# A change to a kernel

A Trainium2 kernel in raw Bass. Each change is traced through the code before it is run; then its result is given, and at the end why.

## The inputs

From the reference program:

~~~python
D_MODEL = 1024
BATCH = 1
SEQ = 256
DEPTH = 1
GRID_W = 64
CTX_LEN = 256
HEAD_DIM = 64
ROPE_THETA = 10000.0
NORM_EPS = 1e-6
Q_BLOCK = 128
DIFF_HEADS = 4
DIFF_V_DIM = 2 * HEAD_DIM
DIFF_WIDTH = DIFF_HEADS * DIFF_V_DIM
GQA_Q_HEADS = 8
GQA_KV_HEADS = 2
GQA_GROUP = GQA_Q_HEADS // GQA_KV_HEADS
GQA_WIDTH = GQA_Q_HEADS * HEAD_DIM
MIX_WIDTH = DIFF_WIDTH + GQA_WIDTH
GQA_KV_WIDTH = GQA_KV_HEADS * HEAD_DIM
IN_COLS = 3 * DIFF_WIDTH + GQA_WIDTH + 2 * GQA_KV_WIDTH
_IN_SPLITS = (DIFF_WIDTH, 2 * DIFF_WIDTH, 3 * DIFF_WIDTH,
              3 * DIFF_WIDTH + GQA_WIDTH, 3 * DIFF_WIDTH + GQA_WIDTH + GQA_KV_WIDTH)
PEER_HEADS = 8
PEER_N_KEYS = 128
PEER_N_EXPERTS = PEER_N_KEYS * PEER_N_KEYS
PEER_QUERY_DIM = 256
PEER_HALF = PEER_QUERY_DIM // 2
PEER_TOPK = 16
PEER_CHUNK = 128
DEPTH_2 = 2
MIX_WIDTH_2 = D_MODEL
FOURIER_WIDTH = MIX_WIDTH_2 // 2
N_HEADS = (MIX_WIDTH_2 - FOURIER_WIDTH) // HEAD_DIM
N_KV_HEADS = 2
KV_GROUP = N_HEADS // N_KV_HEADS
BLOCK = 128
def setup_inputs(seed=0):
    out = dict(first_inputs(seed))
    for name, value in second_inputs(seed + 1).items():
        if name != "x":
            out[name + "_2"] = value
    return out
def setup_inputs(seed=0):
    import zlib
    import numpy as np
    out = dict(_drawn_inputs(seed))
    spreads = {}
    factors = {'norm1_g': 8.0,
     'norm2_g': 8.0,
     'diff_lq1': 8.0,
     'diff_lq2': 3.224,
     'diff_subln_g': 7.713,
     'gqa_q_norm_g': 8.0,
     'gqa_k_norm_g': 8.0,
     'peer_wq': 3.511,
     'peer_subkeys': 3.488,
     'peer_u': 3.946,
     'peer_v': 3.521,
     'norm1_2': 3.694,
     'b_fourier_2': 3.774,
     'q_norm_2': 8.0,
     'k_norm_2': 8.0,
     'sink_2': 8.0,
     'g_fourier_out_2': 6.167,
     'g_attn_out_2': 5.327,
     'norm2_2': 5.524,
     'conv_b_2': 5.462}
    for name, (base, spread) in spreads.items():
        noise = np.random.default_rng([zlib.crc32(name.encode()), seed]).standard_normal(out[name].shape)
        drawn = base * np.exp(spread * noise) if base else spread * noise
        out[name] = __import__('jax').numpy.asarray(drawn.astype(out[name].dtype))
    for name, factor in factors.items():
        out[name] = (out[name] * factor).astype(out[name].dtype)
    return out
~~~

## The kernel

This version passes the check below. Parts that the changes do not touch are left out, as marked.

~~~python
from contextlib import ExitStack
import numpy as np
import concourse.bass as bass
from concourse import mybir
F32 = mybir.dt.float32
F32R = mybir.dt.float32r
U32 = mybir.dt.uint32
ALU = mybir.AluOpType
ACT = mybir.ActivationFunctionType
AX = mybir.AxisListType
P = 128
D = 1024
S = 256
NC = S // P
KD = D // P
EPS = 1e-6
HD = 64
# ... lines 18 to 23 left out
NKEY = 128
LAYERS = 2
FF = 2816
FT = FF // P
FW = 512
NEG = -3.0e38
# ... lines 30 to 39 left out
IN_PIECES = (4, 2, 4, 4, 4)
IP = sum(IN_PIECES)
def in_end(b):
# ... lines 43 to 49 stand in the diff
PIECE = 1024
PIECES = 3
SPLIT = [(0, 4), (1, 2), (2, 4), (5, 4), (6, 4)] + [(7 + j, 4) for j in range(UP)] \
    + [(7 + UP + j, min(4, FT - 4 * j)) for j in range(DOWN)]
# ... lines 54 to 59 left out
P_O, P_UP, P_DOWN = slot_end(2), slot_end(6), slot_end(6 + UP)
assert slot_end(5) == P_O + 6
assert PL % PIECES == 0
S_NORM1, S_NORM2 = 0, 8
S_TILES = 16
MIX_TILES = ((0, 0, 0), (0, 1, 5), (1, 0, 2), (1, 1, 5))
NS = 16
GROUP = 4
GROUPS = TOPK // GROUP
STAGES = NC * PH
# ... lines 70 to 76 stand in the diff
    for name, w in widths.items():
        out[name] = (at, w)
        at += w
    return out, at
CO, CW = offsets(CONST)
LO, LW = offsets(LPAR)
# ... lines 83 to 86 left out
TB = 4
# ... lines 88 to 90 left out
class Chain:
    def __init__(self, eng, sem, passed):
        self.eng, self.sem, self.passed, self.base, self.n = eng, sem, passed, 0, 0
    def run(self, ins, settle=False):
        ins.then_inc(self.sem, 1)
        self.n += 1
        self.eng.wait_ge(self.sem, self.base + self.n)
        if settle:
            self.eng.sem_inc(self.passed, 1)
# ... lines 100 to 105 left out
def program(nc, x, ctx, const, lpar, b1w, wq, sk, uv, lw, out):
    with ExitStack() as stack:
        def sb(name, shape, dt=F32):
            return stack.enter_context(nc.sbuf_tensor(name, shape, dt))
        def sem(name):
            return stack.enter_context(nc.semaphore(name))
        ring = sb("ring", [P, RING, SLOT])
        with nc.sbuf_tensor("arena", [P, 82 * 256], F32) as arena, nc.sbuf_tensor("hT", [P, KD, S], F32) as hT, \
                nc.sbuf_tensor("skb", [P, 2 * PH * NKEY], F32) as skb, nc.sbuf_tensor("wqb", [P, KD, 256], F32) as wqb:
            pass
        arena_r = sb("arena_r", [P, 82 * 256], F32R)
        hH = sb("hH", [P, KD, S], F32R)
# ... lines 118 to 120 left out
        xr = sb("xr", [P, NC, D])
        cst = sb("cst", [P, CW])
        lps = sb("lps", [P, LAYERS, LW])
        lp = sb("lp", [P, LW])
# ... lines 125 to 130 left out
        ps = stack.enter_context(nc.psum_tensor("ps", [P, 8, 512], F32))
# ... lines 132 to 139 left out
        def con(name):
            at, w = CO[name]
            return cst[:, at:at + w]
        def lpv(name):
            at, w = LO[name]
            return lp[:, at:at + w]
        ident = con("ident")
        small_at = [0]
        def small(*shape):
            n = int(np.prod(shape))
            a = sm[:, small_at[0]:small_at[0] + n]
            small_at[0] += n
            return a.rearrange("p (a b) -> p a b", a=shape[0]) if len(shape) == 2 else a
# ... lines 153 to 194 left out
        g2b = wqb[:, 0:4, :].rearrange("p a b -> p (a b)")
# ... lines 196 to 198 left out
        urow = area(8, NC, FW)
        qraw2 = area(12, NC, 512)
        kraw2 = area(16, NC, 128)
        qrow2 = area(17, NC, 512)
        krow2 = area(21, NC, 128)
        vrow2 = area(22, NC, 128)
# ... lines 205 to 216 left out
        hL = area(44, KD, S, of=arena_r)
# ... lines 218 to 228 left out
        modc = small(48, 2)
        scA = small(8, 2)
        sc2 = small(8)
        ss = small(32)
        mean = small(32)
        inv = small(32)
        root = small(32)
        tmp = small(32)
        rstd = small(32)
        lam = small(4)
        nmx = small(2, 2)
# ... lines 240 to 245 stand in the diff
        prob = sb("prob", [P, 2, TOPK])
        dots = sb("dots", [P, 2, TOPK])
# ... lines 248 to 261 left out
        const_in, const2_in, x_in, ctx_in, lpar_in, sk_in, wq_in = (sem(n) for n in (
            "const_in", "const2_in", "x_in", "ctx_in", "lpar_in", "sk_in", "wq_in"))
        slot_in = [sem(f"slot_in{i}") for i in range(RING)]
        act_step, dve_step, passed, pool_passed = sem("act_step"), sem("dve_step"), sem("passed"), sem("pool_passed")
        fills = sem("fills")
# ... lines 267 to 269 left out
        sq_done, var_ready, root_done = sem("sq_done"), sem("var_ready"), sem("root_done")
# ... lines 271 to 289 left out
        pair_free = sem("pair_free")
        dots_ready, gelu_done, w_ready = sem("dots_ready"), sem("gelu_done"), sem("w_ready")
# ... lines 292 to 297 stand in the diff
        act_prod, act_hi = sem("act_prod"), sem("act_hi")
        l_sc, l_masked, l_mx, l_exp, l_pt, l_pto, l_pv, l_pvo = (sem(n) for n in (
            "l_sc", "l_masked", "l_mx", "l_exp", "l_pt", "l_pto", "l_pv", "l_pvo"))
        yt_done, yt_out = sem("yt_done"), sem("yt_out")
        l_yf, l_yfo, l_fo, l_oo, l_x = (sem(n) for n in ("l_yf", "l_yfo", "l_fo", "l_oo", "l_x"))
        up_mid, up_conv, silu_done, act_ready = (sem(n) for n in ("up_mid", "up_conv", "silu_done", "act_ready"))
        dn_out, l_par, out_done = sem("dn_out"), sem("l_par"), sem("out_done")
        block = stack.enter_context(nc.Block())
        def slot(n):
            return ring[:, n % RING, :].rearrange("p (k n) -> p k n", k=KD)
# ... lines 308 to 318 left out
        def transposes(pe, g0, tiles, off=0):
# ... lines 320 to 325 left out
        def leave(eng, ops, g0, parity, off=0):
# ... lines 327 to 357 left out
        def first_high(act, *pieces):
            for p in pieces:
# ... lines 360 to 363 left out
                nc.scalar.activation(wHa[p % PIECES], first_raw(p), ACT.Copy).then_inc(a_hi, 1)
# ... lines 365 to 371 left out
        def mod_high(act, *pieces):
            for p in pieces:
# ... lines 374 to 379 left out
                nc.scalar.activation(wHm[p % PIECES], mod_raw(p), ACT.Copy).then_inc(m_hi, 1)
# ... lines 381 to 387 left out
        def row_tiles(rows, n=NC):
# ... lines 389 to 395 left out
        def in_high(act, *pieces):
            for p in pieces:
# ... lines 398 to 402 left out
                nc.scalar.activation(in_buffers(p)[0][p % PIECES], in_raw(p), ACT.Copy).then_inc(in_hi, 1)
        def in_rest(dve, *pieces):
            for p in pieces:
                dve.wait_ge(in_hi, p + 1)
                high, low = in_buffers(p)
# ... lines 408 to 414 left out
        def out_high(act, *pieces):
            for p in pieces:
# ... lines 417 to 420 left out
                nc.scalar.activation(wHo[p % PIECES], out_raw(p), ACT.Copy).then_inc(wo_hi, 1)
# ... lines 422 to 436 left out
        def weight_high(act, l, *pieces):
            for p in pieces:
                j, q = PIECE_AT[p]
                if q == 0:
                    wait_lslot(act, l, j)
                if p >= PIECES:
                    act.wait_ge(piece_used, l * PL + p - PIECES + 1)
                if P_O <= p < P_UP:
                    for kk in range(2):
                        cols_, k = slice(kk * 512, (kk + 1) * 512), 2 * q + kk
                        last = nc.scalar.activation(wH[p % PIECES][:, cols_], piece_raw(p)[:, cols_], ACT.Copy,
                                                    scale=lpv("gmix")[:, k:k + 1])
                    last.then_inc(w_hi, 1)
                    continue
                nc.scalar.activation(wH[p % PIECES], piece_raw(p), ACT.Copy).then_inc(w_hi, 1)
        def weight_rest(dve, l, *pieces):
            for p in pieces:
                dve.wait_ge(w_hi, l * PL + p + 1)
                if P_O <= p < P_UP:
                    for kk in range(2):
                        cols_, k = slice(kk * 512, (kk + 1) * 512), 2 * PIECE_AT[p][1] + kk
                        last = nc.vector.scalar_tensor_tensor(wL[p % PIECES][:, cols_], piece_raw(p)[:, cols_],
                                                              lpv("gmix")[:, k:k + 1],
                                                              wH[p % PIECES][:, cols_].bitcast(F32),
                                                              ALU.mult, ALU.subtract)
                    last.then_inc(w_lo, 1)
# ... lines 463 to 476 stand in the diff
            return dst[:, 4 * half:4 * half + 4, c * P:(c + 1) * P], ps[:, bank, :].rearrange("p (k n) -> p k n", k=4)
        def mix_high(act, l, i):
            dst, src = mix_part(mixH, i)
            act.wait_ge(mix_tile, l * 4 + i + 1)
            nc.scalar.activation(dst, src, ACT.Copy).then_inc(mix_hi, 1)
# ... lines 482 to 487 left out
        def act_pt(act, m):
# ... lines 489 to 491 left out
            nc.scalar.activation(PT[:, m % 2, 0, :], ps[:, 4, :], ACT.Copy).then_inc(pt_act, 1)
        def heads_norm1(dve, V, run, variance, newton, rotate, cos1, sin1, rt, piece):
            dve.wait_ge(sq_done, 2)
# ... lines 495 to 513 left out
        def _(sp):
            head = CO["lam"][0]
            sp.dma_start(cst[:, 0:head], const[:, 0:head]).then_inc(const_in, 16)
            def b1_used(n):
                if n < MOD_A:
                    sp.wait_ge(a_raw, n + 1)
                    sp.wait_ge(a_lo, 2 * (n + 1))
                elif n < MOD_A + IN1:
                    sp.wait_ge(in_lo, in_end(n - MOD_A))
                elif n < OUT_AT:
                    sp.wait_ge(m_lo, 4 * (n - MOD_A - IN1 + 1))
                else:
                    sp.wait_ge(wo_lo, 4 * (n - OUT_AT + 1))
            def l_used(l, j):
                if j == 3:
                    sp.wait_ge(yt_done, l * 4 + 4)
                elif j == 4:
                    sp.wait_ge(l_yf, l * 2 + 2)
                else:
                    sp.wait_ge(w_lo, l * PL + slot_end(j))
            def load_layer(l, j):
# ... lines 535 to 538 left out
                sp.dma_start(ring[:, n % RING, 0:w], src).then_inc(slot_in[n % RING], 16)
            for n in range(B1_SLOTS):
# ... lines 541 to 543 left out
                sp.dma_start(ring[:, n % RING, 0:w], b1w[n, :, 0:w]).then_inc(slot_in[n % RING], 16)
                if n == 1:
                    sp.dma_start(ctxr, ctx.rearrange("(c p) d -> p c d", p=P)).then_inc(ctx_in, 16)
                    sp.dma_start(xr[:, :, :], x.rearrange("(c p) d -> p c d", p=P)).then_inc(x_in, 16)
                if n == MOD_A + 1:
                    sp.dma_start(cst[:, head:CW], const[:, head:CW]).then_inc(const2_in, 16)
            sp.dma_start(lps[:, :, :], lpar.rearrange("l p n -> p l n")).then_inc(lpar_in, 16)
            sp.wait_ge(modcol_done, MOD_A + MOD_B)
            sp.dma_start(wqb[:, :, :], wq[0, :, :].rearrange("p (k n) -> p k n", k=KD)).then_inc(wq_in, 16)
            sp.wait_ge(in_used, IP)
            sp.dma_start(skb[:, :], sk).then_inc(sk_in, 16)
            with sp.Fori(1, PH) as h:
                sp.wait_ge(q_done, h)
                sp.dma_start(wqb[:, :, :], wq[bass.ds(h, 1), :, :].rearrange("a p (k n) -> (a p) k n", k=KD))\
                    .then_inc(wq_in, 16)
            sp.wait_ge(pair_in[NS - 1], 16 * STAGES)
            for j in range(RING):
                sp.wait_ge(pair_free, NS + TOPK * (STAGES - 1) + 2 * j + 2)
                load_layer(0, j)
            with sp.Fori(0, LAYERS - 1) as l:
# ... lines 564 to 566 left out
                for j in range(RING):
                    l_used(l, LSLOTS - RING + j)
                    load_layer(l + 1, j)
# ... lines 570 to 576 stand in the diff
        def _(pool):
            nc.gpsimd.memset(sil2[:, :, 2:4], 0.0).then_inc(fills, 1)
            nc.gpsimd.memset(zero, 0.0).then_inc(fills, 1)
            nc.gpsimd.memset(ones, 1.0).then_inc(fills, 1)
            def gather(n, c, k):
                pool.wait_ge(pair_free, TOPK * n + k + 1)
                pool.sem_inc(pool_passed, 1)
                pool.indirect_dma_start(pairs_at[k], None, uv,
                                        bass.IndirectOffsetOnAxis(ap=ids[:, c, k:k + 1], axis=0))\
                    .then_inc(pair_in[k], 16)
            def stage(n, c):
                pool.wait_ge(ids_ready, n + 1)
                pool.sem_inc(pool_passed, 1)
# ... lines 590 to 593 left out
            pool.sem_inc(pool_passed, 1)
            for k in range(TOPK):
                if k == 4:
                    pool.wait_ge(mod_used, MOD_C)
                    pool.sem_inc(pool_passed, 1)
                gather(0, 0, k)
            stage(1, 1)
# ... lines 601 to 606 stand in the diff
            def mod_rows(i, bank):
                n = i + IN1 + OUT1
                wait_slot(pe, n)
                for k in range(KD):
                    last = nc.tensor.matmul(ps[0:2, bank, :], sil2[:, k, 0:2], slot(n)[:, k, :],
                                            start=(k == 0), stop=(k == KD - 1))
# ... lines 613 to 643 left out
            def norm1_tiles(*tiles):
                for k in tiles:
                    if k >= TB:
                        pe.wait_ge(n1_lo, k - TB + 1)
# ... lines 648 to 650 left out
            pe.wait_ge(fills, 1)
# ... lines 652 to 667 left out
            for p, (b, q) in enumerate(IN_AT):
# ... lines 669 to 682 left out
                for j in IN_CHUNKS[b]:
                    dst = ps[:, IN_BANK[b] + j, 0:w]
                    for kk in range(kp):
                        k, cols_ = q * kp + kk, slice(kk * w, (kk + 1) * w)
                        high, low = whole_high[p % PIECES][:, cols_], whole_low[p % PIECES][:, cols_]
# ... lines 688 to 760 left out
            pe.wait_ge(fills, 3)
# ... lines 762 to 768 left out
            for k in range(KD):
                if k >= TB:
                    pe.wait_ge(o_lo, k - TB + 1)
# ... lines 772 to 799 left out
            def keys(h):
# ... lines 801 to 809 left out
                for c in range(NC):
                    for s in range(2):
                        at = (2 * c + s) * NKEY
# ... lines 813 to 856 left out
            with pe.Fori(0, LAYERS) as l:
# ... lines 858 to 860 left out
                    pe.wait_ge(tile_dve, off + (T_BASE + g) // 2)
                def group(bank, w, lhs, rhs, n):
# ... lines 863 to 876 stand in the diff
                    for dst, ah, al, cols_, first, end in triples:
                        nc.tensor.matmul(dst, ah, wH[p % PIECES][:, cols_], start=first, stop=False, skip_group_check=True)
# ... lines 879 to 882 left out
                def rows_by(p0, w, banks, high, rest, g0=None):
                    kp = PIECE // w
                    for q in range(KD // kp):
                        if g0 is not None:
                            pe.wait_ge(lo_out, l * S_TILES + g0 + (q + 1) * kp)
                        products(p0 + q, [
# ... lines 889 to 896 stand in the diff
                rows_by(6, 512, (4, 5), hH, hL)
                pe.wait_ge(lproj_out, l * 6 + 6)
                for f in range(4):
                    g = T_BASE + L_AT + f
                    tile_free(pe, g, off)
                    for c in range(NC):
                        last = nc.tensor.matmul(ps[:, g % TB, :], urow[:, c, f * P:(f + 1) * P],
                                                con("dfts")[:, c * 512:(c + 1) * 512], start=(c == 0), stop=(c == 1))
# ... lines 905 to 951 left out
                def turned(m):
# ... lines 953 to 955 left out
                    for g in range(2):
                        for kc in range(NC):
                            at = (2 * g + kc) * P
                            last = nc.tensor.transpose(ps[:, 6 + m % 2, at:at + P], E2[:, m % 2, at:at + P], ident)
                    last.then_inc(l_pt, 1)
                def mix_tiles(i):
# ... lines 962 to 970 left out
                    for k in range(4):
                        at = half * 512 + k * P
# ... lines 973 to 1004 left out
                mix_products(2)
                mix_products(3)
# ... lines 1007 to 1014 stand in the diff
                    for t in range(2):
                        p = P_UP + 2 * ft + t
                        pe.wait_ge(w_lo, l * PL + p + 1)
# ... lines 1018 to 1024 stand in the diff
                            last = nc.tensor.matmul(dst, wL[p % PIECES][:, k * P:(k + 1) * P], hH[:, k, :], start=False,
                                                    stop=(k == KD - 1))
                        last.then_inc(piece_used, 1)
                pe.wait_ge(l_oo, 4 * l + 4)
                for k in range(FT):
                    pe.wait_ge(act_ready, l * FT + k + 1)
# ... lines 1031 to 1037 stand in the diff
            act.wait_ge(const_in, 16)
            nc.scalar.activation(silu, con("c2").rearrange("p (k v) -> p k v", v=2), ACT.Exp, scale=-1.0)\
                .then_inc(silu_exp, 1)
            def table(func):
                chain.run(nc.scalar.activation(unused, con("ident")[:, 0:1], func))
            def squares(rows, acc, j0, n=NC, waste=junk):
                for j in range(n):
                    ins = nc.scalar.activation(waste, rows[:, j, :], ACT.Square, accum_out=acc[:, j0 + j:j0 + j + 1])
                    chain.run(ins)
            def roots(n, call):
                act.wait_ge(var_ready, call)
                nc.scalar.activation(root[:, 0:n], inv[:, 0:n], ACT.Sqrt).then_inc(root_done, 1)
            def mod_row_out(i, bank):
# ... lines 1051 to 1060 left out
                nc.scalar.activation(mod_row(i), ps[0:4 if mod_split(i) else 2, bank, :], ACT.Copy).then_inc(modrow_out, 1)
# ... lines 1062 to 1066 left out
            act.sem_inc(sq_done, 1)
# ... lines 1068 to 1084 left out
            def rows_out(b, j):
                src = ps[:, IN_BANK[b] + j, :]
                if b == 0:
                    nc.scalar.activation(krow[:, j, 0:512], src, ACT.Copy).then_inc(proj_act, 1)
                elif b == 1:
                    nc.scalar.activation(gkraw[:, j, :], src[:, 0:128], ACT.Copy)
                    nc.scalar.activation(vrow[:, j, 512:640], src[:, 128:256], ACT.Copy).then_inc(proj_act, 1)
                elif b == 2:
                    nc.scalar.activation(gqraw[:, j - 2, :], src, ACT.Copy).then_inc(proj_act, 1)
                else:
                    nc.scalar.activation(vrow[:, j, 0:512], src, ACT.Copy).then_inc(proj_act, 1)
# ... lines 1096 to 1107 left out
            nc.scalar.activation(sqq, gqraw, ACT.Square).then_inc(sq_done, 1)
# ... lines 1109 to 1137 left out
            nc.scalar.activation(E[:, 0, :, :], orow[:, :, 0:512], ACT.Square).then_inc(sq_done, 1)
# ... lines 1139 to 1152 left out
            act.sem_inc(sq_done, 1)
# ... lines 1154 to 1200 left out
            squares(xr, ss, 0, 1, waste=junk_h)
            act.sem_inc(sq_done, 1)
            roots(2, 5)
            with act.Fori(0, LAYERS) as l:
# ... lines 1205 to 1218 stand in the diff
                    act.wait_ge(piece_used, l * PL + slot_end(b))
# ... lines 1220 to 1231 stand in the diff
                        nc.scalar.activation(sqq2, qraw2, ACT.Square).then_inc(sq_done, 1)
                        weight_high(act, l, 8, 9)
                        roots(20, l * 4 + 7)
# ... lines 1235 to 1240 left out
                for m in range(8):
# ... lines 1242 to 1250 left out
                    if m < 4:
                        act.wait_ge(yt_done, l * 4 + m + 1)
                        nc.scalar.activation(yT[:, m, :], ps[:, 5, 0:S], ACT.Copy).then_inc(yt_out, 1)
# ... lines 1254 to 1258 left out
                    nc.scalar.activation(PT2[:, m % 2, :], ps[:, 6 + m % 2, :], ACT.Copy).then_inc(l_pto, 1)
# ... lines 1260 to 1268 left out
                mix_square(1, 1).then_inc(sq_done, 1)
# ... lines 1270 to 1275 left out
                act.sem_inc(sq_done, 1)
# ... lines 1277 to 1281 left out
                def gate(ft):
                    act.wait_ge(up_conv, l * 2 * FT + 2 * ft + 2)
                    if ft >= 2:
                        act.wait_ge(act_ready, l * FT + ft - 1)
                    nc.scalar.activation(sig[:, ft % 2, :], conv[:, ft % 2, 0, :], ACT.Silu).then_inc(silu_done, 1)
                def act_high(ft):
                    act.wait_ge(act_prod, l * FT + ft + 1)
                    nc.scalar.activation(actH[:, ft, :], sig[:, ft % 2, :], ACT.Copy).then_inc(act_hi, 1)
                for ft in range(FT):
                    for t in range(2):
                        p = P_UP + 2 * ft + t
                        act.wait_ge(piece_used, l * PL + p + 1)
                        if ft >= 2 and t == 0:
                            act.wait_ge(act_prod, l * FT + ft - 1)
# ... lines 1296 to 1309 left out
        def _(dve):
# ... lines 1311 to 1313 left out
            def variance(n, width):
                run(V.tensor_scalar(mean[:, 0:n], ss[:, 0:n], 1.0 / width, EPS, ALU.mult, ALU.add))
                V.reciprocal(inv[:, 0:n], mean[:, 0:n]).then_inc(var_ready, 1)
            def newton(n, call):
                dve.wait_ge(root_done, call)
                run(V.tensor_tensor(tmp[:, 0:n], root[:, 0:n], root[:, 0:n], ALU.mult))
                run(V.tensor_tensor(tmp[:, 0:n], tmp[:, 0:n], mean[:, 0:n], ALU.mult))
                run(V.tensor_scalar(tmp[:, 0:n], tmp[:, 0:n], -0.5, 1.5, ALU.mult, ALU.add))
                run(V.tensor_tensor(rstd[:, 0:n], root[:, 0:n], tmp[:, 0:n], ALU.mult))
# ... lines 1323 to 1343 left out
            dve.sem_inc(pair_free, NS)
# ... lines 1345 to 1355 left out
            dve.wait_ge(sq_done, 1)
# ... lines 1357 to 1374 left out
            V.tensor_tensor(scA, scA, con("n1g").unsqueeze(2).broadcast_to([P, 8, 2]), ALU.mult).then_inc(modA_ready, 1)
# ... lines 1376 to 1391 left out
            V.reduce_sum(lam[:, 2:4], hot[:, 0:128].rearrange("p (a b) -> p a b", a=2), axis=AX.X).then_inc(lam_sum, 1)
            cos1 = con("cos1").rearrange("p (c d) -> p c d", c=2)
            sin1 = con("sin1").rearrange("p (c d) -> p c d", c=2)
            rt = [xn1[:, 0, 0:512], xn1[:, 0, 512:1024]]
            dve.wait_ge(n1_done, KD)
            def rotated(b, j, count):
                dst = krow[:, j, 0:512] if b == 0 else qrow[:, j - 2, 0:512]
                rotate(dst, ps[:, IN_BANK[b] + j, :], cos1[:, j - 2, :], sin1[:, j - 2, :], 8, 2, rt).then_inc(proj_dve, 1)
# ... lines 1400 to 1411 left out
            dve.sem_inc(qk_ready, 1)
# ... lines 1413 to 1422 left out
            def attn_probs(m):
# ... lines 1424 to 1436 left out
                else:
                    dve.sem_inc(probs_ready, 1)
# ... lines 1439 to 1477 left out
            dve.wait_ge(sq_done, 3)
# ... lines 1479 to 1490 left out
            for k in range(KD):
                dve.wait_ge(o_hi, k + 1)
                src, high = ps[:, k % TB, 0:S], oH[:, k, :].bitcast(F32)
# ... lines 1494 to 1500 left out
            def square_of_chunk1():
                run(V.tensor_tensor_reduce(out=junk_v, in0=xr[:, 1, :], in1=xr[:, 1, :], scale=1.0, scalar=0.0,
                                           op0=ALU.mult, op1=ALU.add, accum_out=ss[:, 1:2]))
            def gated(row, banks, call0):
                for i, (c, n, bank) in enumerate(banks):
                    dst = xr[:, c, n * 512:(n + 1) * 512]
                    t = hot
                    run(V.tensor_tensor(t, ps[:, bank, :], row[:, n * 512:(n + 1) * 512], ALU.mult))
                    V.tensor_tensor(dst, dst, t, ALU.add).then_inc(wo_out, 1)
                    dve.wait_ge(wo_out, call0 + i + 1)
# ... lines 1511 to 1516 left out
            dve.wait_ge(sq_done, 4)
# ... lines 1518 to 1529 left out
            def topk(n, h, c):
                dve.wait_ge(s_done, h + 1)
                dve.sem_inc(passed, 1)
                for s in range(2):
                    top16(sval[:, s, :], sidx[:, s, :], ps[:, 1, (2 * c + s) * NKEY:(2 * c + s + 1) * NKEY])
                dve.sem_inc(topk_read, 1)
# ... lines 1536 to 1557 left out
            def products(n, c, ends=ENDS):
                for g, end in enumerate(ends):
                    start = ends[g - 1] if g else 0
                    for k in range(start, end):
                        dve.wait_ge(pair_in[k], 16 * n + 16)
                        V.tensor_tensor_reduce(out=urows[k], in0=urows[k], in1=hrow[:, c, :],
                                               scale=1.0, scalar=0.0, op0=ALU.mult, op1=ALU.add,
# ... lines 1565 to 1585 left out
            for k in range(8):
                last = V.tensor_scalar(diag2[:, k, :], ident, modc[:, 40 + k, 0:1], None, ALU.mult)
            last.then_inc(gd_ready, 1)
            products(STAGES - 1, 1, LAST_ENDS)
# ... lines 1590 to 1627 stand in the diff
                variance(20, HD)
                weight_rest(dve, l, P_O - 2, P_O - 1)
                newton(20, l * 4 + 7)
                for raw, r0, nh, gain in ((qraw2, 0, 16, "qn"), (kraw2, 16, 4, "kn")):
                    r3 = raw.rearrange("p c (h d) -> p (c h) d", d=HD)
                    run(V.tensor_tensor(r3, r3, rstd[:, r0:r0 + nh].unsqueeze(2).broadcast_to([P, nh, HD]), ALU.mult))
                    run(V.tensor_tensor(r3, r3, lpv(gain).unsqueeze(1).broadcast_to([P, nh, HD]), ALU.mult))
                for c in range(NC):
                    run(rotate(krow2[:, c, :], kraw2[:, c, :], cos2[:, c, :], sin2[:, c, :], 2, 1, rope_t2))
                    last = rotate(qrow2[:, c, :], qraw2[:, c, :], cos2[:, c, :], sin2[:, c, :], 8, 1, rope_t2)
# ... lines 1638 to 1649 left out
                def fourier_rows(c):
                    dve.wait_ge(l_yf, 2 * l + c + 1)
                    V.tensor_tensor(mixr[:, c, 0:512], ps[:, 5, :], lpv("bf"), ALU.add).then_inc(l_yfo, 1)
# ... lines 1653 to 1692 left out
                dve.wait_ge(sq_done, l * 4 + 8)
# ... lines 1694 to 1696 left out
                def mixed(half, n, bank):
                    dve.wait_ge(piece_used, l * PL + P_O + 4 * half + 2 * n + 2)
# ... lines 1699 to 1716 left out
                def gated_value(ft):
                    dve.wait_ge(silu_done, l * FT + ft + 1)
                    V.tensor_tensor(sig[:, ft % 2, :], sig[:, ft % 2, :], conv[:, ft % 2, 1, :], ALU.mult)\
                        .then_inc(act_prod, 1)
                def act_rest(ft):
                    dve.wait_ge(act_hi, l * FT + ft + 1)
                    V.tensor_tensor(actL[:, ft, :], sig[:, ft % 2, :], actH[:, ft, :].bitcast(F32), ALU.subtract)\
                        .then_inc(act_ready, 1)
                for ft in range(FT):
                    for t in range(2):
                        dve.wait_ge(up_mid, l * 2 * FT + 2 * ft + t + 1)
# ... lines 1728 to 1733 left out
                        weight_rest(dve, l, P_UP + 2 * ft + t + PIECES)
                    dve.wait_ge(up_conv, l * 2 * FT + 2 * ft + 2)
# ... lines 1736 to 1739 left out
                act_rest(FT - 2)
                gated_value(FT - 1)
                act_rest(FT - 1)
                weight_rest(dve, l, *range(P_DOWN + PIECES, PL))
                dve.wait_ge(piece_used, (l + 1) * PL)
# ... lines 1745 to 1752 stand in the diff
    if split:
        freq = (np.float32(theta) ** (-np.arange(half, dtype=np.float32) / np.float32(half))).astype(np.float32)
        row, col = np.arange(n) // 64, np.arange(n) % 64
# ... lines 1756 to 1759 left out
    cos = np.concatenate([np.concatenate([np.cos(a), np.cos(a)], 1) for a in ang], 1)
    sin = np.concatenate([np.concatenate([-np.sin(a), np.sin(a)], 1) for a in ang], 1)
# ... lines 1762 to 1766 left out
def kernel(**inp):
# ... lines 1768 to 1770 left out
    def chunks(m):
        return m.reshape(NC, P, -1).transpose(1, 0, 2).reshape(P, -1)
    def cols(vec):
        return vec.reshape(-1, P).T
    def rows(vec):
        return np.broadcast_to(vec.reshape(1, -1), (P, vec.size))
# ... lines 1777 to 1787 left out
    cos1, sin1 = table(S, HD // 2, 10000.0, True)
    cos2, sin2 = table(S, HD, 10000.0, False)
    q, k = np.arange(S)[:, None], np.arange(S)[None, :]
    mask = np.where(np.abs(q - k) <= 128, 0.0, NEG).astype(np.float32)
    cs, sn = dft(S, S ** -0.5)
    cd, sd = dft(FW, FW ** -0.5)
    const = dict(
        ident=np.eye(P, dtype=np.float32),
        c2=np.stack([cols(a["c"][0]), cols(a["c_ctx"])], axis=2).reshape(P, -1),
        bmod=cols(a["b_mod"][0]), n1g=cols(a["norm1_g"][0]), n2g=cols(a["norm2_g"][0]),
        subg=a["diff_subln_g"][0].reshape(P, 1),
        lam=rows(np.concatenate([a[n][0] for n in ("diff_lq1", "diff_lq2", "diff_lk1", "diff_lk2")])),
# ... lines 1800 to 1806 stand in the diff
    parts = dict(dq=win[:, 0:512], dk=win[:, 512:1024], dv=win[:, 1024:1536],
                 gq=swap_heads(win[:, 1536:2048], 1), kv=win[:, 2048:2304])
    wout = np.concatenate([wout[0:512], swap_heads(wout[512:1024], 0)], axis=0)
# ... lines 1810 to 1829 left out
        lw.append(np.stack([slot_of(m) for m in s]))
# ... lines 1831 to 1846 left out
~~~

## The check

Each version is built for the chip and then run in the instruction-level simulator with its race detector on. The run must end, and the outputs must be finite and agree with the reference within bounds. A version can fail by a data race, a semaphore race, a deadlock, NaN or inf, wrong values, a read of memory that it has not written, or a refusal by the build. The simulator fills memory that was never written with NaN and refuses most reads of bytes that still belong to an earlier tile.

## Change 1, to the kernel above

~~~diff
--- before.py
+++ after.py
@@ -43,7 +43,7 @@
     return sum(IN_PIECES[:b + 1])
 UP = FF // 256
 DOWN = (FT + 3) // 4
-LAYER_STEPS = 75 + 2 * FT
+LAYER_STEPS = 78 + 2 * FT
 LSLOTS = 3 + 1 + 1 + 2 + UP + DOWN
 assert LSLOTS % RING == 0
 HALF_SLOTS = (1, 4, LSLOTS - 1)
@@ -70,7 +70,7 @@
 ENDS = tuple(GROUP * (g + 1) for g in range(GROUPS))
 LAST_ENDS = (4, 8, 12, 14, 15, 16)
 CONST = dict(ident=128, c2=16, bmod=48, n1g=8, n2g=8, subg=1, sum4=2, lam=256, gqn=64, gkn=64,
-             cos1=128, sin1=128, cos2=128, sin2=128, iota=16, mask=512, dfts=1024, fg=1024)
+             cos1=128, sin1=128, cos2=128, sin2=128, iota=16, mask=512, dfts=1024, fg=1024, fgc=8)
 LPAR = dict(n1=8, n2=8, qn=64, kn=64, sink=8, gmix=8, bf=512, conv=FT * 8)
 def offsets(widths):
     out, at = {}, 0
@@ -240,6 +240,8 @@
         zs = small(2, 2)
         rz = small(2, 2)
         rzl = small(1)
+        rs1 = small(2)
+        pre = small(2)
         zk = small(2, 2)
         unused = small(1)
         best = sb("best", [P, 2, TOPK])
@@ -292,6 +294,7 @@
         diag_ready = sem("diag_ready")
         x_final = sem("x_final")
         l_rows, lproj_out, l_qk = (sem(n) for n in ("l_rows", "lproj_out", "l_qk"))
+        l_half, l_scale, l_unit = sem("l_half"), sem("l_scale"), sem("l_unit")
         w_hi, w_lo, piece_used = sem("w_hi"), sem("w_lo"), sem("piece_used")
         stile_done, hi_out, lo_out = sem("stile_done"), sem("hi_out"), sem("lo_out")
         mix_tile, mix_hi, mix_lo = sem("mix_tile"), sem("mix_hi"), sem("mix_lo")
@@ -463,14 +466,16 @@
                     continue
                 nc.vector.tensor_tensor(wL[p % PIECES], piece_raw(p), wH[p % PIECES].bitcast(F32), ALU.subtract)\
                     .then_inc(w_lo, 1)
-        def tiles_high(act, l, g0, dst, gain):
-            for k in range(KD):
+        def stile(g0, k):
+            return ps[:, (0, 1, 2, 3, 6, 7, 0, 1)[k] if g0 == S_NORM1 else k, 0:S]
+        def tiles_high(act, l, g0, dst, gain, tiles=range(KD)):
+            for k in tiles:
                 act.wait_ge(stile_done, l * S_TILES + g0 + k + 1)
-                nc.scalar.activation(dst[:, k, :], ps[:, k % TB, 0:S], ACT.Copy, scale=gain[:, k:k + 1]).then_inc(hi_out, 1)
-        def tiles_rest(dve, l, g0, dst, high, gain):
-            for k in range(KD):
+                nc.scalar.activation(dst[:, k, :], stile(g0, k), ACT.Copy, scale=gain[:, k:k + 1]).then_inc(hi_out, 1)
+        def tiles_rest(dve, l, g0, dst, high, gain, tiles=range(KD)):
+            for k in tiles:
                 dve.wait_ge(hi_out, l * S_TILES + g0 + k + 1)
-                nc.vector.scalar_tensor_tensor(dst[:, k, :], ps[:, k % TB, 0:S], gain[:, k:k + 1],
+                nc.vector.scalar_tensor_tensor(dst[:, k, :], stile(g0, k), gain[:, k:k + 1],
                                                high[:, k, :].bitcast(F32), ALU.mult, ALU.subtract).then_inc(lo_out, 1)
         def mix_part(dst, i):
             half, c, bank = MIX_TILES[i]
@@ -570,7 +575,7 @@
             for j in range(RING, LSLOTS):
                 l_used(LAYERS - 1, j - RING)
                 load_layer(LAYERS - 1, j)
-            sp.wait_ge(l_x, LAYERS + 1)
+            sp.wait_ge(dn_out, 4 * LAYERS)
             sp.dma_start(out.rearrange("(c p) d -> p c d", p=P), xr[:, :, :]).then_inc(out_done, 16)
             sp.wait_ge(out_done, 16)
         @block.gpsimd
@@ -601,6 +606,10 @@
             with pool.Fori(1, PH) as i:
                 stage(i * 2, 0)
                 stage(i * 2 + 1, 1)
+            pool.wait_ge(l_unit, 1)
+            pool.sem_inc(pool_passed, 1)
+            nc.gpsimd.memset(con("fg"), 1.0).then_inc(fills, 1)
+            nc.gpsimd.memset(pre, 1.0).then_inc(fills, 1)
         @block.tensor
         def _(pe):
             pe.wait_ge(const_in, 16)
@@ -863,14 +872,18 @@
                     for k in range(n):
                         last = nc.tensor.matmul(ps[:, bank, 0:w], lhs(k), rhs(k), start=(k == 0), stop=(k == n - 1))
                     return last
-                def split_tiles(g0, rows):
+                def split_tiles(rows):
                     for k in range(KD):
-                        g = g0 + k
-                        if g % KD >= TB:
-                            pe.wait_ge(lo_out, l * S_TILES + g - TB + 1)
                         for c in range(NC):
-                            last = nc.tensor.matmul(ps[:, k % TB, c * P:(c + 1) * P], rows[:, c, k * P:(k + 1) * P],
+                            last = nc.tensor.matmul(stile(S_NORM2, k)[:, c * P:(c + 1) * P], rows[:, c, k * P:(k + 1) * P],
                                                     scale_diag[:, c, :], start=True, stop=True)
+                        last.then_inc(stile_done, 1)
+                def raw_tiles(*tiles):
+                    for k in tiles:
+                        if k >= 6:
+                            pe.wait_ge(lo_out, l * S_TILES + S_NORM1 + k - 5)
+                        for c in range(NC):
+                            last = nc.tensor.transpose(stile(S_NORM1, k)[:, c * P:(c + 1) * P], xr[:, c, k * P:(k + 1) * P], ident)
                         last.then_inc(stile_done, 1)
                 def products(p, triples):
                     pe.wait_ge(w_lo, l * PL + p + 1)
@@ -889,8 +902,10 @@
                             (ps[:, banks[c], 0:w], high[:, q * kp + kk, c * P:(c + 1) * P],
                              rest[:, q * kp + kk, c * P:(c + 1) * P], slice(kk * w, (kk + 1) * w),
                              q + kk == 0, q * kp + kk == KD - 1) for c in range(NC) for kk in range(kp)])
-                pe.wait_ge(l_rows, 2 * l + 1)
-                split_tiles(S_NORM1, xr)
+                pe.wait_ge(l_half, 2 * l + 1)
+                raw_tiles(0, 1, 2, 3)
+                pe.wait_ge(l_half, 2 * l + 2)
+                raw_tiles(4, 5, 6, 7)
                 rows_by(0, 512, (4, 5), hH, hL, S_NORM1)
                 rows_by(4, 256, (6, 7), hH, hL)
                 pe.wait_ge(lproj_out, l * 6 + 2)
@@ -1007,8 +1022,8 @@
                 pe.wait_ge(mix_lo, l * 4 + 4)
                 for i in range(4, 8):
                     mix_products(i)
-                pe.wait_ge(l_rows, 2 * l + 2)
-                split_tiles(S_NORM2, xr)
+                pe.wait_ge(l_rows, l + 1)
+                split_tiles(xr)
                 for ft in range(FT):
                     if ft >= 2:
                         pe.wait_ge(up_conv, l * 2 * FT + 2 * (ft - 2) + 2)
@@ -1018,7 +1033,7 @@
                         dst = ps[:, 2 * (ft % 2) + t, 0:S]
                         for k in range(KD):
                             if ft == 0 and t == 0:
-                                pe.wait_ge(lo_out, l * S_TILES + S_NORM2 + max(k + 1, TB + 1))
+                                pe.wait_ge(lo_out, l * S_TILES + S_NORM2 + k + 1)
                             high = wH[p % PIECES][:, k * P:(k + 1) * P]
                             nc.tensor.matmul(dst, high, hH[:, k, :], start=(k == 0), stop=False)
                             nc.tensor.matmul(dst, high, hL[:, k, :], start=False, stop=False)
@@ -1031,7 +1046,6 @@
                     products(P_DOWN + k, [
                         (ps[:, 4 + 2 * n + c, :], actH[:, k, c * P:(c + 1) * P], actL[:, k, c * P:(c + 1) * P],
                          slice(n * 512, (n + 1) * 512), k == 0, k == FT - 1) for c in range(NC) for n in range(2)])
-                pe.wait_ge(dn_out, 4 * l + 4)
         @block.scalar
         def _(act):
             chain = Chain(act, act_step, passed)
@@ -1205,14 +1219,20 @@
                 off = l * (L_TILES // 2)
                 chain.enter(l, 9)
                 table(ACT.Sqrt)
+                act.wait_ge(l_half, 2 * l + 1)
+                weight_high(act, l, 0)
+                act.wait_ge(l_par, l + 1)
+                tiles_high(act, l, S_NORM1, hH, lpv("n1"), range(4))
+                weight_high(act, l, 1)
+                tiles_high(act, l, S_NORM1, hH, lpv("n1"), range(4, KD))
+                weight_high(act, l, 2)
                 act.wait_ge(l_x, l + 1)
                 squares(xr, ss, 0, 1)
                 act.sem_inc(sq_done, 1)
+                weight_high(act, l, 3)
                 roots(2, l * 4 + 6)
-                weight_high(act, l, 0)
-                act.wait_ge(l_par, l + 1)
-                tiles_high(act, l, S_NORM1, hH, lpv("n1"))
-                weight_high(act, l, 1, 2, 3, 4)
+                weight_high(act, l, 4)
+                act.wait_ge(l_scale, l + 1)
                 for b in range(3):
                     if b == 1:
                         weight_high(act, l, 5, 6, 7)
@@ -1220,12 +1240,13 @@
                     for c in range(NC):
                         src = ps[:, 4 + (2 * b + c) % 4, :]
                         if b == 0:
-                            nc.scalar.activation(qraw2[:, c, :], src, ACT.Copy).then_inc(lproj_out, 1)
+                            nc.scalar.activation(qraw2[:, c, :], src, ACT.Copy, scale=rs1[:, c:c + 1]).then_inc(lproj_out, 1)
                         elif b == 1:
-                            nc.scalar.activation(kraw2[:, c, :], src[:, 0:128], ACT.Copy)
-                            nc.scalar.activation(vrow2[:, c, :], src[:, 128:256], ACT.Copy).then_inc(lproj_out, 1)
+                            nc.scalar.activation(kraw2[:, c, :], src[:, 0:128], ACT.Copy, scale=rs1[:, c:c + 1])
+                            nc.scalar.activation(vrow2[:, c, :], src[:, 128:256], ACT.Copy, scale=rs1[:, c:c + 1])\
+                                .then_inc(lproj_out, 1)
                         else:
-                            nc.scalar.activation(urow[:, c, :], src, ACT.Copy).then_inc(lproj_out, 1)
+                            nc.scalar.activation(urow[:, c, :], src, ACT.Copy, scale=rs1[:, c:c + 1]).then_inc(lproj_out, 1)
                     if b == 1:
                         act.wait_ge(lproj_out, l * 6 + 4)
                         nc.scalar.activation(sqk2, kraw2, ACT.Square)
@@ -1590,38 +1611,56 @@
             dve.wait_ge(gb_done, 2)
             V.tensor_copy(g2b.rearrange("p (b n) -> p b n", b=2), ps[:, 2:4, :]).then_inc(gb_out, 1)
             dve.wait_ge(gb_out, 2)
+            dve.wait_ge(lpar_in, 16)
+            at = LO["n1"][0]
+            run(V.tensor_tensor(lps[:, 0, at:at + 8], lps[:, 0, at:at + 8], con("fgc"), ALU.mult))
             for c in range(NC):
                 dve.wait_ge(pair_free, NS + TOPK * (STAGES - 1 + c))
-                gated(g2b, [(c, n, 4 + 2 * c + n) for n in range(2)], 4 + 2 * c)
+                for n in range(2):
+                    gated(g2b, [(c, n, 4 + 2 * c + n)], 4 + 2 * c + n)
+                    if c == 1:
+                        dve.sem_inc(l_half, 1)
             square_of_chunk1()
             dve.wait_ge(sq_done, 5)
             variance(2, D)
             newton(2, 5)
-            for c in range(NC):
-                run(V.scalar_tensor_tensor(xr[:, c, :], xr[:, c, :], rstd[:, c:c + 1], con("fg"), ALU.mult, ALU.mult))
-            dve.wait_ge(lpar_in, 16)
+            run(V.tensor_copy(pre, rstd[:, 0:2]))
             cos2 = con("cos2").rearrange("p (c d) -> p c d", c=2)
             sin2 = con("sin2").rearrange("p (c d) -> p c d", c=2)
             mask = con("mask").rearrange("p (c n) -> p c n", c=2)
-            dve.sem_inc(l_x, 1)
             with dve.Fori(0, LAYERS) as l:
                 off = l * (L_TILES // 2)
                 chain.enter(l, LAYER_STEPS)
                 def normed(call):
                     square_of_chunk1()
-                    if call == 6:
-                        V.tensor_copy(lp[:, :], lps[:, bass.ds(l, 1), :].rearrange("p a n -> p (a n)")).then_inc(l_par, 1)
                     dve.wait_ge(sq_done, l * 4 + call)
                     variance(2, D)
                     newton(2, l * 4 + call)
                     for c in range(NC):
                         last = V.tensor_scalar(scale_diag[:, c, :], ident, rstd[:, c:c + 1], None, ALU.mult)
                     last.then_inc(l_rows, 1)
-                normed(6)
+                V.tensor_copy(lp[:, :], lps[:, bass.ds(l, 1), :].rearrange("p a n -> p (a n)")).then_inc(l_par, 1)
                 dve.wait_ge(l_par, l + 1)
                 weight_rest(dve, l, 0)
-                tiles_rest(dve, l, S_NORM1, hL, hH, lpv("n1"))
-                weight_rest(dve, l, *range(1, P_O - 2))
+                tiles_rest(dve, l, S_NORM1, hL, hH, lpv("n1"), range(4))
+                weight_rest(dve, l, 1)
+                tiles_rest(dve, l, S_NORM1, hL, hH, lpv("n1"), range(4, KD))
+                weight_rest(dve, l, 2)
+                dve.wait_ge(stile_done, l * S_TILES + S_NORM1 + KD)
+                dve.wait_ge(fills, 2 * l + 3)
+                for c in range(NC):
+                    run(V.scalar_tensor_tensor(xr[:, c, :], xr[:, c, :], pre[:, c:c + 1], con("fg"), ALU.mult, ALU.mult))
+                dve.sem_inc(l_x, 1)
+                weight_rest(dve, l, 3)
+                square_of_chunk1()
+                dve.wait_ge(sq_done, l * 4 + 6)
+                variance(2, D)
+                weight_rest(dve, l, 4)
+                newton(2, l * 4 + 6)
+                run(V.tensor_tensor(rs1, rstd[:, 0:2], pre, ALU.mult))
+                dve.sem_inc(l_scale, 1)
+                dve.sem_inc(l_unit, 1)
+                weight_rest(dve, l, *range(5, P_O - 2))
                 dve.wait_ge(sq_done, l * 4 + 7)
                 run(V.tensor_reduce(ss[:, 0:16], sqq2.rearrange("p c (h d) -> p (c h) d", d=HD), AX.X, ALU.add))
                 run(V.tensor_reduce(ss[:, 16:20], sqk2.rearrange("p c (h d) -> p (c h) d", d=HD), AX.X, ALU.add))
@@ -1745,8 +1784,9 @@
                 for i in range(4):
                     dst = xr[:, i % 2, (i // 2) * 512:(i // 2 + 1) * 512]
                     V.tensor_tensor(dst, dst, ps[:, 4 + i, :], ALU.add).then_inc(dn_out, 1)
-                dve.wait_ge(dn_out, 4 * l + 4)
-                dve.sem_inc(l_x, 1)
+                    if i % 2 == 1:
+                        dve.wait_ge(dn_out, 4 * l + i + 1)
+                        dve.sem_inc(l_half, 1)
                 chain.leave(LAYERS)
 def table(n, d, theta, split):
     half = d // 2
@@ -1800,7 +1840,7 @@
         gqn=rows(a["gqa_q_norm_g"][0]), gkn=rows(a["gqa_k_norm_g"][0]),
         cos1=chunks(cos1), sin1=chunks(sin1), cos2=chunks(cos2), sin2=chunks(sin2),
         iota=rows(np.arange(16, dtype=np.float32)), mask=chunks(mask),
-        dfts=chunks(np.concatenate([cs, sn], axis=1)), fg=rows(a["final_norm_g"]),
+        dfts=chunks(np.concatenate([cs, sn], axis=1)), fg=rows(a["final_norm_g"]), fgc=cols(a["final_norm_g"]),
         sum4=np.tile(np.eye(2, dtype=np.float32), (P // 2, 1)))
     const = np.ascontiguousarray(np.concatenate([const[n] for n in CONST], axis=1))
     win, wout, wmod = a["w_in"][0], a["w_out"][0], a["w_mod"][0]
~~~

### Trace

1. Hunks in order.
- `LAYER_STEPS` goes from 75 to 78 plus 2*FT.
- `CONST` gains `fgc=8` at its end.
- `rs1` and `pre` take two columns each of `sm`.
- New semaphores: `l_half`, `l_scale`, `l_unit`.
- `stile` maps norm1 tiles to banks 0,1,2,3,6,7,0,1 and norm2 tiles to banks 0..7; `tiles_high` and `tiles_rest` take ranges.
- SP's last wait becomes `dn_out` >= 8.
- Pool later sets `con("fg")` and `pre` to 1.0, with two `fills`.
- PE: `raw_tiles` transposes unscaled `xr`; `l_rows` counts once a layer; the norm2 `lo_out` wait is `k + 1`; the tail `dn_out` wait goes.
- ACT: pieces 0..4 interleave with tiles and squares; the projection copies scale by `rs1`.
- DVE: layer 0's `n1` is multiplied by `fgc`; the final norm moves into the loop; `l_half` is raised per column half.
- Host: `fgc=cols(...)`.

2. Algebra. In layer 0 the projection input is `xr * fgc * n1`, and its rows are scaled by `rs1 = rstd * pre`. The residual becomes `xr * pre * fg`, and `rstd` is measured on that. This equals the old normalised product, because a row scale commutes with a matmul over columns. In layer 1 `pre` and `fg` are 1 and only `lps[:, 0]` was multiplied, so `n1` is plain. `lp` is copied from `lps` in each trip, after the multiply's `run` wait. The values close.

3. Chain count. The removed `normed(6)` had 1 square, 1 variance run and 4 newton runs: 6. The new body has 2 `scalar_tensor_tensor`, 1 square, 1 variance, 4 newton and 1 `rs1`: 9. The difference is 3, which matches 78.

4. First entry, l=0. Does PE transpose `xr` too early? `gated` with c=1, n=0 waits `wo_out` >= 7 before `l_half` becomes 1; by then columns 0:512 of both chunks are final. `raw_tiles(0, 1, 2, 3)` write banks 0..3. Banks 2 and 3 were copied to `g2b` before `gb_out` reached 2. At `l_half` = 2, bank 7 has been read, so tiles 4 and 5 may use banks 6 and 7. Banks 4 and 5 were read in the c=0 trip, so `rows_by(0, ...)` may write them. The two engines never share a bank here.

5. Reuse of banks 0 and 1. Tile 6 waits `lo_out` >= l*16+1 and tile 7 waits l*16+2. A low part is written only after its `hi_out`, so both readers of tile 0 or 1 have finished. `rows_by(4, 256, (6, 7), ...)` comes after `rows_by(0, ...)`, whose last q waits `lo_out` >= l*16+8, so tiles 4 and 5 have left banks 6 and 7.

6. Can ACT overwrite `g2b` or other first-block data through `wH` or `hH` because it now waits only `l_half` >= 1? Before its loop ACT runs `roots(2, 5)`, which needs `var_ready` 5. DVE raises that in `variance(2, D)`, after all four gated pieces and `square_of_chunk1`. ACT therefore cannot enter the loop before the gate reads finish. `roots(2, 5)` closes it.

7. Layer 1 entry. `l_half` = 3 comes after DVE's `wait_ge(piece_used, (l + 1) * PL)` and two waited adds, from banks 4 and 5. So `wH[0..2]`, `hH` and `hL` have no PE readers left when ACT and DVE rewrite them. Banks 6 and 7 are read by adds 2 and 3, before `l_half` = 4. The deleted PE `dn_out` wait is covered by these two. `lp` is rewritten in DVE order after the up loop, where DVE waited `up_mid` and `silu_done`; ACT's reads inside left-out lines are not visible.

8. In-place scaling of `xr`. DVE waits `stile_done` >= l*16+8, so the transposes of all eight tiles have finished reading. ACT's earlier chunk 0 read was met by `sq_done` >= 5 in layer 0. Each `run` waits before `l_x` is raised, and ACT squares only at `l_x` >= l+1. SBUF order closes.

9. Do the Pool memsets race DVE's reads? The two xr steps and the `rs1` step are waited by `run` before `l_unit`. Pool waits `l_unit` >= 1 and writes. DVE in layer 1 waits `fills` >= 5: three early memsets plus both late ones. Layer 0 needs 3. Both targets are SBUF, legal for GpSimd; the Trainium skill states that only PSUM is closed to it. PE's waits on `fills` 1 and 3 are already met when 4 and 5 arrive. `fgc` lies after `lam`, in the second constant DMA with `fg` and `cos1`; the DVE wait on that DMA is in a left-out line, while `cos1` and `fg` already depended on it.

10. Deadlock walk. ACT runs piece 0, tiles 0..3, piece 1, tiles 4..7, piece 2; DVE follows the same order. PE tiles 6 and 7 need low parts 1 and 2, produced before DVE asks for `hi_out` 5. Pieces 1 and 2 need no `piece_used`. DVE then scales `xr` and raises `l_x`; ACT squares, raises `sq_done`, and converts piece 3, needing `piece_used` l*PL+1, which PE reaches with `lo_out` 2. DVE finishes `weight_rest` 3 and `variance`; ACT's `roots` follows, then piece 4; DVE takes piece 4, then `newton`, then `l_scale`. ACT's b=0 copies wait `l_scale`. Pieces 5..7 come later on both sides. No cycle appears.

11. Norm2. `l_rows` reaches l+1 after the second normalisation, so the out-projection banks have been consumed by DVE. Tiles occupy banks 0..7. The first up product writes bank 0 after `lo_out` S_NORM2+1, when tile 0 has left it. At k=7 it has waited S_NORM2+8, so banks 1..3 and later 4..7 are free.

12. Output. Eight `dn_out` increments come only from the eight adds into `xr`, so SP's wait covers all of them. `l_x` would end at 2, and no printed wait asks for 3.

13. Open questions. `squares(xr, ss, 0, 1)` and `square_of_chunk1` now run while `hH`, `hL`, `wH` and `wL` are live; the places of `junk` and `junk_v` are left out. The width of `sm`, four columns fuller, is also left out. The ACT Copy with a `[P, 1]` scale is the form `tiles_high` already uses, and an SBUF pointer scale is legal by the Trainium skill's ScalarE page.

14. Weighing. No printed line gives a fault. The riskiest new access is the in-place `xr` rewrite beside PE's transposes, closed by `dve.wait_ge(stile_done, l * S_TILES + S_NORM1 + KD)`. What remains is an unseen scratch overlap or the size of `sm`. The forecast is a pass.

Verdict before the run: it passes the check (chance of passing: 72 in 100).

### Result

The version passed the check. It also gave the right result on a Trainium2 chip.

## Why change 1 passed

A near version failed with a data race:

~~~text
RaceCondition: Single-core race (core 0)
WRITE(arena_r) without proper synchronization with prior op READ(arena_r) which is PE instruction #3439, but this WRITE is only synchronized with PE instructions through #3430.
Prior Instruction I-4659 :  PE Matmult out=[dt.float32@ps_set+2560:[[4096, 128], [1, 512]]] in=[dt.float32r@arena_r_set+14848:[[20992, 128], [1, 512]], dt.float32r@arena_r_set+10624:[[20992, 128], [1, 128]]] start_tensor_calc=False stop_tensor_calc=False tile_size=(128, 128) tile_position=(0, 0) 
[cut]
~~~

From that version to this one:

~~~diff
--- before.py
+++ after.py
@@ -1220,4 +1220,5 @@
                 chain.enter(l, 9)
                 table(ACT.Sqrt)
+                act.wait_ge(l_half, 2 * l + 1)
                 weight_high(act, l, 0)
                 act.wait_ge(l_par, l + 1)
~~~

The weakest point is the start of layer 1. `weight_high(act, l, 0)` rewrites `wH[0]`, and its only buffer guard, `if p >= PIECES`, skips pieces 0, 1 and 2. As `PL % PIECES == 0`, buffer 0 last held piece PL-3 of layer 0. ACT converts the last piece, PL-1, after waiting for only PL-3 used pieces, so PE may still be reading buffer 0.

The old code had `act.wait_ge(l_x, l + 1)` before piece 0. The change moves that wait below pieces 0 to 2. The added `act.wait_ge(l_half, 2 * l + 1)` takes its place: DVE raises `l_half` to 3 only after `dve.wait_ge(piece_used, (l + 1) * PL)`.

The near version lacks only that wait. Its message shows a write to `arena_r` against a read by PE #3439, synchronized only through #3430. The matmul's output offset 2560 is 5 * 512, bank 5, which the down products use. The pair is likely ACT's `wH[0]` write against a layer 0 down product; the writing engine is not printed. Pieces 1 and 2 follow `act.wait_ge(l_par, l + 1)`, which DVE also raises after that `piece_used` wait. In layer 0, `roots(2, 5)` precedes the loop.

The ordering rule comes from the code; the message confirms it.

The trace in hindsight. Step 7 decided it: `l_half` = 3 follows DVE's wait for all used pieces, so `wH[0..2]` has no readers left. It did not quote ACT's own wait, which the near run shows to be the essential line, and step 14 ranked the `xr` rewrite as riskier. Step 3's 6 against 9 runs, step 5's `lo_out` counts and step 9's `fills` 3 and 5 recount correctly. Step 13 rested on left-out lines: the result settles that `sm` had room, and that the places of `junk` and `junk_v` gave no fault in this run. The left-out constant wait of step 9 gave none either.

To carry over. When a loop-top wait is moved below the first buffer writes of a trip, check what still orders those writes after the previous trip's last readers, especially where the per-piece guard skips the first pieces.
